# A change to a kernel

A Trainium2 kernel in raw Bass. Each change is traced through the code before it is run; then its result is given, and at the end why.

## The inputs

From the reference program:

~~~python
D_MODEL = 1024
BATCH = 1
SEQ = 256
DEPTH = 1
CHUNK = 64
N_PREV_CHUNKS = 8
HEAD_DIM = 64
N_HEADS_A = 8
REL_CLIP = 128
N_HEADS_B = 8
N_KV_B = 2
N_IDX_HEADS = 8
IDX_DIM = 64
TOPK_MAX = 256
Q_BLOCK = 128
ROPE_THETA = 500000.0
ROT_DIM = HEAD_DIM // 4
D_FF = 2816
EPS = 1e-6
WIDTH_A = N_HEADS_A * HEAD_DIM
WIDTH_B = N_HEADS_B * HEAD_DIM
WIDTH_KV_B = N_KV_B * HEAD_DIM
SPLIT_SIZES = (WIDTH_A, WIDTH_A, WIDTH_A,
               WIDTH_B, WIDTH_KV_B, WIDTH_KV_B,
               N_IDX_HEADS * IDX_DIM, IDX_DIM,
               N_IDX_HEADS,
               D_MODEL, D_MODEL)
D_IN = sum(SPLIT_SIZES)
DEPTH_2 = 4
N_MIXERS = 3
SB_HEADS = 16
SB_HEAD_DIM = D_MODEL // SB_HEADS
SB_Q_BLOCK = 128
CONV_WIDTH = 3
GLA_HEADS = 4
GLA_DK = D_MODEL // 2
GLA_DV = D_MODEL
GLA_DK_HEAD = GLA_DK // GLA_HEADS
GLA_DV_HEAD = GLA_DV // GLA_HEADS
GLA_GATE_RANK = 16
GLA_GATE_NORMALIZER = 16.0
GLA_CHUNK = 64
D_FF_2 = 4 * D_MODEL
RMS_EPS = 1e-6
_drawn_inputs = setup_inputs
def setup_inputs(seed=0):
    out = dict(first_inputs(seed))
    for name, value in second_inputs(seed + 1).items():
        if name != "x":
            out[name + "_2"] = value
    return out
def setup_inputs(seed=0):
    import zlib
    import numpy as np
    out = dict(_drawn_inputs(seed))
    spreads = {}
    factors = {'n3_g': 3.928, 'gla_b_gate_2': 3.127, 'gla_head_norm_2': 6.81}
    for name, (base, spread) in spreads.items():
        noise = np.random.default_rng([zlib.crc32(name.encode()), seed]).standard_normal(out[name].shape)
        drawn = base * np.exp(spread * noise) if base else spread * noise
        out[name] = __import__('jax').numpy.asarray(drawn.astype(out[name].dtype))
    for name, factor in factors.items():
        out[name] = (out[name] * factor).astype(out[name].dtype)
    return out
~~~

## The kernel

This version passes the check below. Parts that the changes do not touch are left out, as marked.

~~~python
from contextlib import ExitStack
import numpy as np
import concourse.bass as bass
from concourse import mybir
F32 = mybir.dt.float32
F32R = mybir.dt.float32r
ALU = mybir.AluOpType
ACT = mybir.ActivationFunctionType
AX_X = mybir.AxisListType.X
P = 128
SEQ = 256
NT = SEQ // P
D = 1024
KT = D // P
BANK = 512
PANELS = 4
PART = PANELS * BANK
EPS = 1e-6
FAR = -1.0e30
TAKEN = -3.0e38
FF1 = 2816
FF1_STEP = 256
# ... lines 23 to 27 left out
C_QB, C_QI, C_KB, C_KI, C_VB, C_WI = 0, 512, 1024, 1152, 1280, 1408
C_QA, C_KA, C_VA, C_GA, C_GB = 1536, 2048, 2560, 3072, 4096
PCOLS = 5120
ROPE_HEADS = 20
TOPK = 64
SPAN = 384
K_ID, K_ONES, K_GT, K_LT, K_LE, K_COS, K_SIN, KCOLS = 0, 128, 256, 384, 512, 576, 608, 640
ARENA = 6656
EXP_LN_SET = 6
QK_BANKS = {"mix_ab": 9, "mix_sb": 8, "mix_conv": 4, "mix_gla": 4}
def kind_is(stages, i, *kinds):
    return stages[i]["kind"] in kinds
def stage_list():
    st = []
    cnt = {}
    def add(kind, **kw):
        kw["kind"] = kind
        st.append(kw)
        return kw
    add("bound", add=None, final=False, turn=True)
    add("gated"); add("bound", add=0.5, final=False, turn=True)
    add("lin", doubles=5); add("mix_ab"); add("branch"); add("turn"); add("out")
    add("bound", add=1.0, final=False, turn=True)
    add("gated"); add("bound", add=0.5, final=True, turn=True)
    for layer in range(DEPTH2):
        add("lin", doubles=3)
        add(("mix_sb", "mix_conv", "mix_gla")[layer % 3])
        if layer % 3 == 2:
            add("turn")
        add("out"); add("bound", add="rms", final=False, turn=True)
        add("squared"); add("bound", add="rms", final=False, turn=layer < DEPTH2 - 1)
    add("store")
    run = {k: 0 for k in ("gain", "y", "xt", "x", "acc", "lin", "tr", "up", "sq", "gt", "chain",
                          "sb", "qk", "qka", "qkd", "rms", "ffn")}
    for s in st:
        s.update({"n_" + k: v for k, v in run.items()})
        kind = s["kind"]
        if kind in QK_BANKS:
# ... lines 66 to 68 left out
        if kind == "bound":
# ... lines 70 to 73 left out
            if s["add"] is not None:
                run["x"] += 1
            if s["final"]:
                run["gain"] += 1
                run["chain"] += NT
                run["x"] += 1
            if s["turn"]:
                run["gain"] += 1
                run["chain"] += 1
        if kind == "turn" or kind == "bound" and s["turn"]:
            run["tr"] += 1
            run["xt"] += 1
        if kind in ("branch", "mix_gla") or kind == "bound" and s["turn"]:
            run["y"] += 1
        if kind in ("mix_ab", "mix_sb", "mix_conv"):
            run["xt"] += 1
        if kind in ("out", "gated", "squared"):
            run["acc"] += 1
            run["ffn"] += kind != "out"
        if kind == "lin":
            run["lin"] += 2 * s["doubles"]
        elif kind == "mix_sb":
            run["sb"] += 1
        elif kind == "mix_gla":
            run["gain"] += 1
            run["chain"] += NT
        elif kind == "gated":
            run["up"] += FF1_ITERS
            run["gt"] += FF1_ITERS
        elif kind == "squared":
            run["up"] += FF2_ITERS
            run["sq"] += FF2_ITERS
    for before, s in zip(st, st[1:]):
        if before["kind"] == "turn" or before["kind"] == "bound" and before["turn"]:
            s["turns_here"] = before
    for i, s in enumerate(st):
        s["woven"] = st[i + 1] if kind_is(st, i, "lin") and kind_is(st, i + 1, "mix_conv", "mix_gla") else None
        s["norms"] = sum(b["kind"] == "bound" and b["turn"] for b in st[:i])
        s["xt"], s["xt_tr"] = s["n_xt"], s["n_tr"]
        s["y"] = s["n_y"] - (s["kind"] == "turn")
    return st, run
def constants():
    c = np.zeros((P, KCOLS), np.float32)
    p = np.arange(P)[:, None]
    f = np.arange(P)[None, :]
    c[:, K_ID:K_ID + P] = p == f
    c[:, K_ONES:K_ONES + P] = 1.0
    c[:, K_GT:K_GT + P] = p > f
    c[:, K_LT:K_LT + P] = p < f
    c[:, K_LE:K_LE + 64] = (p % 64) <= f[:, :64]
    inv = np.power(np.float32(500000.0), -np.arange(0, 16, 2, dtype=np.float32) / np.float32(16)).astype(np.float32)
    ang = (np.arange(SEQ, dtype=np.float32)[:, None] * inv[None, :]).astype(np.float32)
    cos = np.cos(ang).astype(np.float32).reshape(NT, P, 8)
    sin = np.sin(ang).astype(np.float32).reshape(NT, P, 8)
    for t in range(NT):
        c[:, K_COS + 16 * t:K_COS + 16 * t + 16] = np.concatenate([cos[t], cos[t]], 1)
        c[:, K_SIN + 16 * t:K_SIN + 16 * t + 16] = np.concatenate([-sin[t], sin[t]], 1)
    return c
def build(nc, x_in, w_parts, gains, const_in, bias_line, conv_w, gla_low, gla_up, gla_b, out):
    STAGES, TOTAL = stage_list()
    with ExitStack() as ctx:
        def sb(name, shape, dt=F32):
            return ctx.enter_context(nc.sbuf_tensor(name, shape, dt))
        def sem(name):
            return ctx.enter_context(nc.semaphore(name))
        raw = [sb(f"raw{s}", [P, PART]) for s in range(4)]
        whi = [sb(f"whi{s}", [P, PART], F32R) for s in range(4)]
        wlo = [sb(f"wlo{s}", [P, PART], F32R) for s in range(4)]
# ... lines 142 to 159 left out
        ps = ctx.enter_context(nc.psum_tensor("ps", [P, 8, BANK], F32))
        ident = const[:, K_ID:K_ID + P]
        Y = arena[:, 0:2048].rearrange("p (t d) -> p t d", t=NT)
        R = arena[:, 2048:3072].rearrange("p (t f) -> p t f", t=NT)
        H = arena[:, 3072:4096].rearrange("p (t f) -> p t f", t=NT)
        JUNK = [arena[:, 2048:3072], arena[:, 3072:4096]]
        SUM_NORM, FINAL_NORM, ROW_NORM = 0, 2, 4
        RS, NEG_RS = 7, 8
        EG = arena[:, 4096:4608].rearrange("p (t f) -> p t f", t=NT)
        BIAS = arena[:, 4608:6656].rearrange("p (h k) -> p h k", h=8)
        ROPE_A = arena[:, 3584:3904].rearrange("p (h e) -> p h e", e=16)
        ROPE_B = arena[:, 3904:4224].rearrange("p (h e) -> p h e", e=16)
        REL = [proj[:, 0, 0:384], proj[:, 0, 384:768]]
        IXS = proj[:, 0, 768:1152]
        MSK = proj[:, 1, 0:384]
        SC = [proj[:, 0, 1536:1920], proj[:, 0, 1920:2304], proj[:, 1, 384:768], proj[:, 1, 768:1152]]
        PTB = [proj[:, 1, 1536:1920], proj[:, 1, 1920:2304]] + REL
        spare = [arena[:, 4096 + SPAN * i:4096 + SPAN * (i + 1)] for i in range(6)]
        spare += [proj[:, t, 3072 + SPAN * i:3072 + SPAN * (i + 1)] for t in range(NT) for i in range(5)]
        SA, SN, SL, SW = spare[0:4], spare[4:8], spare[8:12], spare[12:16]
        B_BANKS = (1, 3, 4, 5)
        HT = arena[:, 2048:4112].rearrange("p (k n) -> p k n", k=KT)
        AC = arena[:, 4112:6160].rearrange("p (k n) -> p k n", k=KT)
        GQK = arena[:, 0:2048]
        GC = arena[:, 2048:3072]
        GL = arena[:, 3072:4096]
        GQX = arena[:, 4096:5120]
        GQI = arena[:, 5120:6144]
        LOW = arena[:, 6144:6400]
        SQUARES = arena[:, 6144:6400]
        WLOW_HI = hhi[:, 0, 0, :].rearrange("p (k n) -> p k n", n=16)
        WLOW_LO = hlo[:, 0, 0, :].rearrange("p (k n) -> p k n", n=16)
        EL = arena[:, 6400:6416]
        GKN = GQK[:, 0:1024]
        STATES = [GL, GC, proj[:, 0, 3072:4096]]
        UPDATE_BANKS = (6, 4, 6)
        GK = [proj[:, 0, 3072:3328], proj[:, 0, 3328:3840], proj[:, 0, 3840:4608], proj[:, 1, 3072:4096]]
        GKS = proj[:, 1, 4096:5120]
        GS = proj[:, 0, 4608:5120]
        def acc_tile(t):
            return ps[:, 2 * t:2 * t + 2, :].rearrange("p b n -> p (b n)")
# ... lines 201 to 241 left out
        dve_step = sem("dve_step")
# ... lines 243 to 293 left out
        state_ready = sem("state_ready")
        go_ready = sem("go_ready")
        swish_ready = sem("swish_ready")
        swish_done = sem("swish_done")
        out_done = sem("out_done")
        GAINS = TOTAL["gain"]
        def first_turned(index):
            return 1 if STAGES[index - 1]["kind"] == "mix_gla" else 0
        def last_down(down_slots):
            return [3] if down_slots == [2] else down_slots
        def more_weights(index):
            return any(s["kind"] in ("gated", "squared", "lin", "out", "branch") for s in STAGES[index + 1:])
        class Slots:
            def __init__(self):
                self.n = [0, 0, 0, 0]
            def take(self, s):
                self.n[s] += 1
                return self.n[s] - 1
        class Steps:
            def __init__(self, eng, s):
                self.eng, self.s, self.n = eng, s, 0
            def __call__(self, ins):
                self.n += 1
                ins.then_inc(self.s, 1)
                self.eng.wait_ge(self.s, self.n)
        block = ctx.enter_context(nc.Block())
        @block.sync
        def _(sp):
# ... lines 322 to 324 left out
            def load_part(s, part, n):
                if not isinstance(n, int) or n >= 1:
                    sp.wait_ge(lo_ready[s], n)
                sp.dma_start(raw[s][:], w_parts[bass.ds(part, 1), :, :].rearrange("a p n -> (a p) n")
                             ).then_inc(raw_in[s], 16)
            def load_parts(slot_ids):
                for s in slot_ids:
                    load_part(s, state["part"], slots.take(s))
                    state["part"] += 1
            def loop_parts(slot_ids, first, last):
                base, part0 = list(slots.n), state["part"]
                with sp.Fori(first, last) as i:
                    for j, s in enumerate(slot_ids):
                        load_part(s, (i - first) * len(slot_ids) + (part0 + j), (i - first) + base[s])
                for s in slot_ids:
                    slots.n[s] += last - first
                state["part"] += (last - first) * len(slot_ids)
            def load_gains(upto):
                while gains_sent[0] < min(upto, GAINS):
                    q = gains_sent[0]
                    if q >= 2:
                        sp.wait_ge(gain_used, q - 1)
                    sp.dma_start(gain[:, q % 2, :], gains[q:q + 1, :].to_broadcast([P, D])
                                 ).then_inc(gain_in[q % 2], 16)
                    gains_sent[0] += 1
            def load_ffn(down_slots, s, iters):
                load_parts([0, 1])
                load_parts([0, 1] + down_slots)
                load_gains(s["n_gain"] + 2)
                loop_parts([0, 1] + down_slots, 2, iters)
                load_parts(last_down(down_slots))
# ... lines 356 to 375 left out
        def _(act):
# ... lines 377 to 385 left out
            def split_hi(s, n):
                act.wait_ge(raw_in[s], (n + 1) * 16)
                if not isinstance(n, int) or n >= 1:
                    act.wait_ge(w_used[s], n)
                nc.scalar.activation(whi[s][:], raw[s][:], ACT.Copy).then_inc(hi_ready[s], 1)
            def split_next(ids):
                for s in ids:
                    split_hi(s, slots.take(s))
            def split_early(index):
                if more_weights(index):
                    split_next([0, 1])
            def sigmoid(g):
                step(nc.scalar.activation(g, g, ACT.Exp, scale=-1.0))
                step(nc.scalar.activation(g, g, ACT.Ln, bias=1.0))
                return nc.scalar.activation(g, g, ACT.Exp, scale=-1.0)
            def chain_log(st, c0, c1, chain):
                act.wait_ge(var_ready, chain + 1)
                nc.scalar.activation(st[:, 2, c0:c1], st[:, 1, c0:c1], ACT.Ln).then_inc(log_ready, 1)
                act.wait_ge(log_ready, chain + 1)
                nc.scalar.activation(st[:, 3, c0:c1], st[:, 2, c0:c1], ACT.Exp, scale=-0.5).then_inc(rs_ready, 1)
            def ffn(index, s, iters, gated):
                dslots = [2] if gated else [2, 3]
                up0 = s["n_up"]
                kt = 2 if gated else 4
                def hidden_hi(i):
                    act.wait_ge(ht_ready, i + (up0 + 1))
                    nc.scalar.activation(hhi[:, :, 0:kt, :], ps[:, 6:8, 0:kt * P].rearrange("p t (k n) -> p t k n", k=kt),
                                         ACT.Copy).then_inc(hhi_ready, 1)
                def activate(i, n1):
                    act.wait_ge(w_used[1], n1 + 1)
                    if gated:
                        if not isinstance(i, int) or i >= 1:
                            act.wait_ge(h_ready, i + up0)
                        for t in range(NT):
# ... lines 420 to 426 left out
                    else:
                        if not isinstance(i, int) or i >= 1:
                            act.wait_ge(h_ready, i + up0)
                        for t in range(NT):
# ... lines 431 to 433 left out
                def tile_sigmoid(t, done, after_exp, after_log):
                    after_exp(nc.scalar.activation(EG[:, t, :], ps[:, 4 + t, 0:FF1_STEP], ACT.Exp,
                                                   scale=stat[:, NEG_RS, ROW_NORM + t:ROW_NORM + t + 1]))
                    after_log(nc.scalar.activation(EG[:, t, :], EG[:, t, :], ACT.Ln, bias=1.0))
                    nc.scalar.activation(EG[:, t, :], EG[:, t, :], ACT.Exp, scale=-1.0).then_inc(done, 1)
                def body(i, n, after):
                    hidden_hi(i - 1)
                    for q in dslots:
                        split_hi(q, n[q])
                    after(0)
                    activate(i, n[1])
                    after(1)
# ... lines 446 to 461 left out
                def step_of(i, base):
                    n = {q: (i - 1) + base[q] for q in dslots}
                    n[1] = (i - 1) + (base[1] - 1)
                    body(i, n, lambda q: split_hi(q, (i - 1) + base[q]))
# ... lines 466 to 488 left out
            def lin(index, s):
                base = s["n_lin"]
                def evac(j, slot, n):
                    act.wait_ge(w_used[slot], n + 1)
                    for t in range(NT):
                        ins = nc.scalar.activation(proj[:, t, bass.ds(j * BANK, BANK)], ps[:, 3 + slot + t, :], ACT.Copy,
                                                   scale=stat[:, RS, ROW_NORM + t:ROW_NORM + t + 1])
                    ins.then_inc(lin_evac, 1)
                if s["woven"] is not None:
                    mix = s["woven"]
                    if mix["kind"] == "mix_gla":
                        act.wait_ge(small_sem, 64)
                        nc.scalar.activation(WLOW_HI, wlow[:], ACT.Copy).then_inc(wlow_hi_ready, 1)
# ... lines 502 to 531 left out
            def turned_hi(s, t, half):
                b = 2 * t + half
                act.wait_ge(tr_ready, 4 * s["xt_tr"] + b + 1)
                nc.scalar.activation(xhi[:, 4 * half:4 * half + 4, t * P:(t + 1) * P],
                                     ps[:, b, :].rearrange("p (k n) -> p k n", k=4), ACT.Copy).then_inc(xhi_ready, 1)
            def squares(t, col):
                return nc.scalar.activation(JUNK[t], x[:, t, :], ACT.Square, accum_out=stat[:, 0, col:col + 1])
            def bound(s):
# ... lines 540 to 542 left out
                    def first_tile(half):
                        if t == 1 and s["turn"]:
                            turned_hi(s, 0, half)
# ... lines 546 to 571 left out
                if s["turn"]:
                    for t in range(NT):
                        if s["add"] is not None:
                            act.wait_ge(x_ready, xs - (1 - t) * (1 + s["final"]))
                        else:
                            act.wait_ge(x_tile_in[t], 16)
# ... lines 578 to 584 left out
            def copy_t(base, b, scale=1.0, dst=None):
                act.wait_ge(qk_tr, base + b + 1)
                d = dst if dst is not None else arena[:, b * BANK:(b + 1) * BANK]
                return nc.scalar.activation(d, ps[:, b % 4, :], ACT.Copy, scale=scale).then_inc(qk_act, 1)
# ... lines 589 to 596 left out
                def exps(u):
                    act.wait_ge(nmax_ready, u + 1)
                    for t, (a, b) in enumerate(((256, 384), (0, 256))):
                        ins = nc.scalar.activation(SC[u % 4][:, a:b], SC[u % 4][:, a:b], ACT.Exp, scale=-1.0,
                                                   bias=unit_stat[:, 0, u % 4, t:t + 1],
                                                   accum_out=unit_stat[:, 1, u % 4, t:t + 1])
                    ins.then_inc(p_exp, 1)
                def pt_copy(u):
                    act.wait_ge(ptr_ready, u + 1)
                    if u >= 4:
                        act.wait_ge(pv_ready, u - 3)
                    nc.scalar.activation(PTB[u % 4], ps[:, 6 + u % 2, 0:SPAN], ACT.Copy).then_inc(pt_ready, 1)
                def o_hi(b):
                    act.wait_ge(pv_ready, 4 * b + 4)
                    nc.scalar.activation(xhi[:, 2 * b:2 * b + 2, :], ps[:, b, :].rearrange("p (k n) -> p k n", k=2),
                                         ACT.Copy).then_inc(xhi_ready, 1)
# ... lines 613 to 653 left out
            def sb_o_hi(u0, b):
                act.wait_ge(sbpv_ready, u0 + 4 * b + 4)
                nc.scalar.activation(xhi[:, 2 * b:2 * b + 2, :], ps[:, b, :].rearrange("p (k n) -> p k n", k=2),
                                     ACT.Copy).then_inc(xhi_ready, 1)
# ... lines 658 to 670 left out
            def mix_conv(s):
                for b in range(4):
                    act.wait_ge(conv_ready, b + 1)
                    nc.scalar.activation(xhi[:, 2 * b:2 * b + 2, :], AC[:, 2 * b:2 * b + 2, :], ACT.Copy).then_inc(xhi_ready, 1)
            def gla_aside(s, j):
# ... lines 676 to 688 left out
                elif j == 3:
# ... lines 690 to 697 left out
                    nc.scalar.activation(EL[:], EL[:], ACT.Exp).then_inc(gx_ready, 1)
            def mix_gla(s, turn):
                split_next([0, 1])
                act.wait_ge(lin_evac, s["n_lin"])
# ... lines 702 to 709 left out
                for t in range(NT):
                    act.wait_ge(go_ready, t + 1)
                    for h in range(4):
                        ins = nc.scalar.activation(SQUARES, acc_tile(t)[:, h * 256:(h + 1) * 256], ACT.Square,
# ... lines 714 to 751 left out
        def _(dve):
            slots = Slots()
            step = Steps(dve, dve_step)
            def split_lo(s, n):
                dve.wait_ge(hi_ready[s], n + 1)
                nc.vector.tensor_tensor(wlo[s][:], raw[s][:], whi[s][:].bitcast(F32), ALU.subtract).then_inc(lo_ready[s], 1)
            def split_next(ids):
                for s in ids:
                    split_lo(s, slots.take(s))
            def split_early(index):
                if more_weights(index):
                    split_next([0, 1])
            def rsqrt_chain(st, c0, c1, chain, width, halves=False):
                dve.wait_ge(sum_ready, chain + 1)
                if halves:
                    step(nc.vector.tensor_tensor(st[:, 0, c0:c1], st[:, 0, c0:c1], st[:, 9, c0:c1], ALU.add))
                nc.vector.tensor_scalar(st[:, 1, c0:c1], st[:, 0, c0:c1], 1.0 / width, EPS, ALU.mult, ALU.add
                                        ).then_inc(var_ready, 1)
                dve.wait_ge(rs_ready, chain + 1)
                step(nc.vector.tensor_tensor(st[:, 4, c0:c1], st[:, 3, c0:c1], st[:, 3, c0:c1], ALU.mult))
                step(nc.vector.tensor_tensor(st[:, 5, c0:c1], st[:, 4, c0:c1], st[:, 1, c0:c1], ALU.mult))
                step(nc.vector.tensor_scalar(st[:, 6, c0:c1], st[:, 5, c0:c1], -0.5, 1.5, ALU.mult, ALU.add))
                step(nc.vector.tensor_tensor(st[:, RS, c0:c1], st[:, 6, c0:c1], st[:, 3, c0:c1], ALU.mult))
            def wait_gain(q):
                dve.wait_ge(gain_in[q % 2], 16 * (q // 2 + 1))
            def turned_lo(s, t):
                for half in range(2):
                    dve.wait_ge(xhi_ready, 4 * s["xt"] + 2 * t + half + 1)
                    part = (slice(None), slice(4 * half, 4 * half + 4), slice(t * P, (t + 1) * P))
                    nc.vector.tensor_tensor(xlo[part], ps[:, 2 * t + half, :].rearrange("p (k n) -> p k n", k=4),
                                            xhi[part].bitcast(F32), ALU.subtract).then_inc(xlo_ready, 1)
# ... lines 783 to 805 left out
                    def plus_scaled_sum(cols):
                        return nc.vector.scalar_tensor_tensor(out=x[:, t, cols], in0=acc_tile(t)[:, cols], scalar=s["add"],
                                                              in1=x[:, t, cols], op0=ALU.mult, op1=ALU.add)
                    def plus_normed_sum(cols):
                        return nc.vector.scalar_tensor_tensor(out=x[:, t, cols], in0=Y[:, t, cols],
                                                              scalar=stat[:, RS, SUM_NORM + t:SUM_NORM + t + 1],
                                                              in1=x[:, t, cols], op0=ALU.mult, op1=ALU.add)
                    def normed(cols):
                        return nc.vector.scalar_tensor_tensor(out=x[:, t, cols], in0=x[:, t, cols],
                                                              scalar=stat[:, RS, FINAL_NORM + t:FINAL_NORM + t + 1],
                                                              in1=gain[:, q % 2, cols], op0=ALU.mult, op1=ALU.mult)
# ... lines 817 to 858 left out
                def hidden_lo(i):
                    dve.wait_ge(hhi_ready, i + (up0 + 1))
                    nc.vector.tensor_tensor(hlo[:, :, 0:kt, :], ps[:, 6:8, 0:kt * P].rearrange("p t (k n) -> p t k n", k=kt),
                                            hhi[:, :, 0:kt, :].bitcast(F32), ALU.subtract).then_inc(hlo_ready, 1)
                def gate_tile(t):
                    return nc.vector.scalar_tensor_tensor(out=R[:, t, 0:FF1_STEP], in0=ps[:, 4 + t, 0:FF1_STEP],
                                                          scalar=stat[:, RS, ROW_NORM + t:ROW_NORM + t + 1], in1=EG[:, t, :],
                                                          op0=ALU.mult, op1=ALU.mult)
                def up_times_gate(t):
                    return nc.vector.scalar_tensor_tensor(out=H[:, t, 0:FF1_STEP], in0=ps[:, 4 + t, FF1_STEP:2 * FF1_STEP],
                                                          scalar=stat[:, RS, ROW_NORM + t:ROW_NORM + t + 1],
                                                          in1=R[:, t, 0:FF1_STEP], op0=ALU.mult, op1=ALU.mult)
                def gate(i):
                    if not gated:
                        return
                    dve.wait_ge(sig_ready, i + (gt0 + 1))
                    for t in range(NT):
                        ins = gate_tile(t)
                    ins.then_inc(gact_ready, 1)
                    dve.wait_ge(gact_ready, i + (gt0 + 1))
                    for t in range(NT):
                        ins = up_times_gate(t)
                    ins.then_inc(h_ready, 1)
                def body(i, n, after):
                    hidden_lo(i - 1)
                    for q in dslots:
                        split_lo(q, n[q])
                    after(0)
                    gate(i)
                    after(1)
# ... lines 889 to 899 left out
                def step_of(i, base):
                    body(i, {q: (i - 1) + base[q] for q in dslots}, lambda q: split_lo(q, (i - 1) + base[q]))
# ... lines 902 to 949 left out
            def copy_t(base, b, scale=1.0, dst=None):
                dve.wait_ge(qk_tr, base + b + 1)
                d = dst if dst is not None else arena[:, b * BANK:(b + 1) * BANK]
                if scale == 1.0:
                    nc.vector.tensor_copy(d, ps[:, b % 4, :]).then_inc(qk_dve, 1)
                else:
                    nc.vector.tensor_scalar(d, ps[:, b % 4, :], scale, None, ALU.mult).then_inc(qk_dve, 1)
            def mixed_lo(s, b):
                dve.wait_ge(xhi_ready, 4 * s["n_xt"] + b + 1)
                nc.vector.tensor_tensor(xlo[:, 2 * b:2 * b + 2, :], ps[:, b, :].rearrange("p (k n) -> p k n", k=2),
                                        xhi[:, 2 * b:2 * b + 2, :].bitcast(F32), ALU.subtract).then_inc(xlo_ready, 1)
# ... lines 961 to 984 left out
                def top_round():
                    for t, (a, b) in enumerate(((256, 384), (0, 256))):
                        nc.vector.max(top8[:, t, :], IXS[:, a:b]).then_inc(dve_step, 1)
                        step.n += 1
                    for t, (a, b) in enumerate(((256, 384), (0, 256))):
                        dve.wait_ge(dve_step, step.n - 1 if t == 0 else step.n - 1)
                        nc.vector.match_replace(IXS[:, a:b], top8[:, t, :], IXS[:, a:b], TAKEN).then_inc(dve_step, 1)
                        step.n += 1
# ... lines 993 to 1006 left out
                def least(u):
                    dve.wait_ge(biased, u + 1)
                    nc.vector.tensor_reduce(unit_stat[:, 0, u % 4, 0:1], SC[u % 4][:, 256:384], AX_X, ALU.min)
                    nc.vector.tensor_reduce(unit_stat[:, 0, u % 4, 1:2], SC[u % 4][:, 0:256], AX_X, ALU.min
                                            ).then_inc(nmax_ready, 1)
# ... lines 1012 to 1044 left out
            def mix_sb(s):
# ... lines 1046 to 1049 left out
                for u in range(18):
# ... lines 1051 to 1060 left out
                    if 0 <= v < 16:
# ... lines 1062 to 1065 left out
                        nc.vector.tensor_tensor(SW[v % 4], SL[v % 4], ps[:, 6 + v % 2, 0:SPAN], ALU.subtract
                                                ).then_inc(arg_ready, 1)
                    if v >= 3 and (v - 3) % 4 == 3 and u < 18:
                        mixed_lo(s, (v - 3) // 4 - 0) if (v - 3) // 4 < 3 else None
                mixed_lo(s, 3)
            def conv_aside(s, j):
# ... lines 1072 to 1079 left out
                for pair in range(4):
                    for tap in (1, 2):
                        for k in (2 * pair, 2 * pair + 1):
# ... lines 1083 to 1087 left out
                            step.n += 1
                            if tap == 2 and k % 2 == 1:
                                continue
                            dve.wait_ge(dve_step, step.n - 1)
                dve.wait_ge(dve_step, step.n)
            def mix_conv(s):
                def pair_lo(b):
                    dve.wait_ge(xhi_ready, 4 * s["n_xt"] + b + 1)
                    nc.vector.tensor_tensor(xlo[:, 2 * b:2 * b + 2, :], AC[:, 2 * b:2 * b + 2, :],
                                            xhi[:, 2 * b:2 * b + 2, :].bitcast(F32), ALU.subtract).then_inc(xlo_ready, 1)
                for b in range(4):
                    dve.wait_ge(b_turned, b + 1)
                    nc.vector.tensor_tensor(AC[:, 2 * b:2 * b + 2, :], AC[:, 2 * b:2 * b + 2, :],
                                            ps[:, B_BANKS[b], :].rearrange("p (k n) -> p k n", k=2), ALU.mult).then_inc(conv_ready, 1)
                    if b >= 1:
                        pair_lo(b - 1)
                pair_lo(3)
            def gla_aside(s, j):
# ... lines 1106 to 1140 left out
                elif j == 4:
# ... lines 1142 to 1145 left out
                    for a in range(4):
# ... lines 1147 to 1149 left out
                        nc.vector.tensor_tensor(g, g, kt64[:, :, 0:w], ALU.mult).then_inc(qk_scaled, 1)
            def mix_gla(s, turn):
                split_next([0])
                dve.wait_ge(gs_ready, 1)
                for half in (0, 64):
                    for a in range(4):
# ... lines 1156 to 1159 left out
                        ins = nc.vector.tensor_tensor(o, i0, m, ALU.mult)
                        if not (half == 64 and a == 3):
                            step(ins)
                ins.then_inc(gs_sb, 1)
# ... lines 1164 to 1184 left out
                for t in range(NT):
# ... lines 1186 to 1188 left out
                    for h in range(4):
                        ins = nc.vector.scalar_tensor_tensor(
                            out=Y[:, t, h * 256:(h + 1) * 256], in0=acc_tile(t)[:, h * 256:(h + 1) * 256],
                            scalar=gstat[:, RS, 4 * t + h:4 * t + h + 1], in1=gain[:, q % 2, h * 256:(h + 1) * 256],
                            op0=ALU.mult, op1=ALU.mult)
                        if not (t == 1 and h == 3):
                            step(ins)
                    if t == 0:
# ... lines 1197 to 1203 left out
            for index, s in enumerate(STAGES):
# ... lines 1205 to 1225 left out
                elif kind == "mix_conv":
                    mix_conv(s)
                elif kind == "mix_gla":
                    mix_gla(s, STAGES[index + 1])
        @block.gpsimd
        def _(pool):
# ... lines 1232 to 1237 left out
            def squared(s):
                up0 = s["n_up"]
                def square(i):
                    pool.wait_ge(relu_ready, i + (s["n_sq"] + 1))
                    if not isinstance(i, int) or i >= 1:
                        pool.wait_ge(ht_ready, i + up0)
                    nc.gpsimd.tensor_tensor(H[:], R[:], R[:], ALU.mult).then_inc(h_ready, 1)
# ... lines 1245 to 1266 left out
            def mix_sb(s):
                u0 = 16 * s["n_sb"]
                causal = const[:, K_LT:K_LT + P].unsqueeze(1).to_broadcast([P, 2, P])
                def diagonal(buf):
                    return buf.rearrange("p (b n) -> p b n", n=P)[:, 0:3:2, :]
                for u in range(18):
# ... lines 1273 to 1276 left out
                    if v >= 0:
                        pool.wait_ge(w_exp, u0 + v + 1)
                        nc.gpsimd.tensor_tensor(diagonal(SW[v % 4]), diagonal(SW[v % 4]), causal, ALU.mult).then_inc(w_ready, 1)
            def mix_gla(s):
                pool.wait_ge(qk_act, s["n_qka"] + 2)
                pool.wait_ge(qk_dve, s["n_qkd"] + 2)
                pool.wait_ge(gx_ready, 1)
                nc.gpsimd.tensor_tensor(GQI, GQI, GQK[:, 0:1024], ALU.mult).then_inc(qk_pool, 1)
                pool.wait_ge(gx_ready, 7)
                nc.gpsimd.tensor_tensor(GKS, GKS, GQK[:, 1024:2048], ALU.mult).then_inc(qk_pool, 1)
                pool.wait_ge(swish_ready, 1)
                e = proj[:, :, 0:D]
                nc.gpsimd.tensor_tensor(e, e, proj[:, :, 2 * D:3 * D], ALU.mult).then_inc(swish_done, 1)
            for s in STAGES:
# ... lines 1291 to 1297 left out
                elif kind == "mix_conv":
                    pool.wait_ge(lin_evac, s["n_lin"] - 2)
                    for t in range(NT):
                        nc.gpsimd.tensor_tensor(proj[:, t, 0:D], proj[:, t, 0:D], proj[:, t, D:2 * D], ALU.mult
                                                ).then_inc(conv_in, 1)
                elif kind == "mix_gla":
                    mix_gla(s)
        @block.tensor
        def _(pe):
            slots = Slots()
            pe.wait_ge(const_sem, 16)
            def keep_clock(bank, n):
                for _ in range(n):
                    nc.tensor.transpose(ps[:, bank, SPAN:SPAN + P], ident, ident)
            def split_mm(out_ap, a_hi, a_lo, w_slot, panel, first, last):
                wh = whi[w_slot][:, panel * BANK:(panel + 1) * BANK]
                wl = wlo[w_slot][:, panel * BANK:(panel + 1) * BANK]
                nc.tensor.matmul(out_ap, a_hi, wh, start=first, stop=False)
                nc.tensor.matmul(out_ap, a_hi, wl, start=False, stop=False)
                return nc.tensor.matmul(out_ap, a_lo, wh, start=False, stop=last)
            def job(banks, slot_ids, n, pairs_of=None):
                for j, s in enumerate(slot_ids):
                    pe.wait_ge(lo_ready[s], n[s] + 1)
                    for kk in range(PANELS):
                        k = j * PANELS + kk
                        if pairs_of is not None and k % 2 == 0:
                            pe.wait_ge(xlo_ready, 4 * (pairs_of["n_xt"] - 1) + k // 2 + 1)
                        for t in range(NT):
                            ins = split_mm(ps[:, banks[t], :], xhi[:, k, t * P:(t + 1) * P], xlo[:, k, t * P:(t + 1) * P],
                                           s, kk, k == 0, k == KT - 1)
                    ins.then_inc(w_used[s], 1)
            def job_by_tile(s, banks, slot_ids, n, acc=False, tile_done=None):
                turn = s.get("turns_here") if slot_ids[0] == 0 else None
                for t in range(NT):
                    if turn is not None and t == 0:
                        turn_y(turn, 0)
                        keep_clock(6, 9)
                    for j, q in enumerate(slot_ids):
                        if t == 0:
                            pe.wait_ge(lo_ready[q], n[q] + 1)
                        for kk in range(PANELS):
                            k = j * PANELS + kk
                            if turn is not None and k % 4 == 0:
                                pe.wait_ge(xlo_ready, 4 * (s["n_xt"] - 1) + 2 * t + k // 4 + 1)
                            elif k == 0:
                                pe.wait_ge(xlo_ready, 4 * s["n_xt"])
                            ins = split_mm(ps[:, banks[t], :], xhi[:, k, t * P:(t + 1) * P], xlo[:, k, t * P:(t + 1) * P],
                                           q, kk, k == 0, k == KT - 1)
                            if turn is not None and t == 0 and k == 5:
                                turn_y(turn, 1)
                                keep_clock(6, 4)
                        if tile_done is not None and t == 0 and j == 1:
                            ins.then_inc(tile_done, 1)
                        if t == NT - 1 and not (acc and j == 1):
                            ins.then_inc(w_used[q], 1)
                    if acc:
                        ins.then_inc(acc_ready, 1)
                if acc:
                    pe.wait_ge(acc_ready, NT * (s["n_acc"] + 1))
                    pe.sem_inc(w_used[slot_ids[1]], 1)
            def wide(slot_ids, n, a_hi, a_lo, kt, first, last, bank0=0, last_sem=None):
                for j, s in enumerate(slot_ids):
                    pe.wait_ge(lo_ready[s], n[s] + 1)
                    for kk in range(2):
                        k = 2 * j + kk
                        for t in range(NT):
                            for c in range(2):
                                ins = split_mm(ps[:, bank0 + 2 * t + c, :], a_hi(t, k), a_lo(t, k), s, 2 * kk + c,
                                               first and k == 0, last and k == kt - 1)
                    ins.then_inc(w_used[s] if j + 1 < len(slot_ids) or last_sem is None else last_sem, 1)
            def ffn(s, iters, gated):
                dslots = [2] if gated else [2, 3]
                up0 = s["n_up"]
                kt = 2 if gated else 4
                def up(n):
                    job((4, 5), (0, 1), n)
                def down(i, n, first):
                    pe.wait_ge(hlo_ready, i + (up0 + 1))
                    wide(dslots, n, lambda t, k: hhi[:, t, k, :], lambda t, k: hlo[:, t, k, :], kt, first, False)
                def turn(i, last=False):
                    pe.wait_ge(h_ready, i + (up0 + 1))
                    for t in range(NT):
                        for k in range(kt):
                            ins = nc.tensor.transpose(ps[:, 6 + t, k * P:(k + 1) * P], H[:, t, k * P:(k + 1) * P], ident)
                        if last and t == 0:
                            ins.then_inc(ht_tile0, 1)
                    ins.then_inc(ht_ready, 1)
                ids = [0, 1] + dslots
                job_by_tile(s, (4, 5), (0, 1), {q: slots.take(q) for q in (0, 1)}, tile_done=up_tile0)
                keep_clock(6, 16)
                turn(0)
                n = {q: slots.take(q) for q in ids}
# ... lines 1390 to 1405 left out
                n = {q: slots.take(q) for q in dslots}
                keep_clock(4, 16)
                for t in range(NT):
                    if t == 0:
# ... lines 1410 to 1412 left out
                    for j, q in enumerate(dslots):
                        if t == 0:
                            pe.wait_ge(lo_ready[q], n[q] + 1)
                        for kk in range(2):
                            k = 2 * j + kk
                            for c in range(2):
                                ins = split_mm(ps[:, 2 * t + c, :], hhi[:, t, k, :], hlo[:, t, k, :], q, 2 * kk + c,
                                               False, k == kt - 1)
                        if t == NT - 1 and j + 1 < len(dslots):
                            ins.then_inc(w_used[q], 1)
                    ins.then_inc(acc_ready, 1)
                pe.wait_ge(acc_ready, NT * (s["n_acc"] + 1))
                pe.sem_inc(w_used[dslots[-1]], 1)
            def lin(s):
                base = s["n_lin"]
                def two(d, n, first):
                    for c in range(2):
                        if not first:
                            pe.wait_ge(lin_evac, d * 2 + (base + c - 1))
                        ids = (0, 1) if c == 0 else (2, 3)
                        if first and c == 0:
                            job_by_tile(s, (4, 5), ids, n)
                        else:
                            job((4 + 2 * c, 5 + 2 * c), ids, n)
                if s["woven"] is not None:
                    mix = s["woven"]
                    aside = conv_aside if mix["kind"] == "mix_conv" else gla_aside
                    for j in range(2 * s["doubles"]):
                        ids = (0, 1) if j % 2 == 0 else (2, 3)
                        n = {q: slots.take(q) for q in ids}
                        if j == 0:
                            job_by_tile(s, (4, 5), ids, n)
                        else:
                            if j >= 2:
                                pe.wait_ge(lin_evac, base + j - 1)
                            job((4 + 2 * (j % 2), 5 + 2 * (j % 2)), ids, n)
                        aside(mix, j)
                    return
                two(0, {q: slots.take(q) for q in range(4)}, True)
                n0 = list(slots.n)
                with pe.Fori(1, s["doubles"]) as d:
                    two(d, {q: (d - 1) + n0[q] for q in range(4)}, False)
                for q in range(4):
                    slots.n[q] += s["doubles"] - 1
            def out_layer(s, before):
                streamed = before in ("mix_conv", "mix_sb")
                first_pairs = 3 if before == "mix_sb" else 1
                if streamed:
                    pe.wait_ge(xlo_ready, 4 * (s["n_xt"] - 1) + first_pairs)
                    job((0, 2), (0, 1), {q: slots.take(q) for q in (0, 1)}, pairs_of=s)
                else:
                    job_by_tile(s, (0, 2), (0, 1), {q: slots.take(q) for q in (0, 1)})
                job_by_tile(s, (1, 3), (2, 3), {q: slots.take(q) for q in (2, 3)}, acc=True)
            def branch(s):
                pe.wait_ge(xlo_ready, 4 * (s["n_xt"] - 1) + 2)
                wide((0, 1), {q: slots.take(q) for q in (0, 1)}, lambda t, k: xhi[:, k, t * P:(t + 1) * P],
                     lambda t, k: xlo[:, k, t * P:(t + 1) * P], 4, True, True, bank0=4, last_sem=br_ready)
                pe.wait_ge(br_ready, 1)
                pe.sem_inc(w_used[1], 1)
                pe.wait_ge(xlo_ready, 4 * s["n_xt"])
                n = {q: slots.take(q) for q in (2, 3)}
                for t in range(NT):
                    for j, q in enumerate((2, 3)):
                        if t == 0:
                            pe.wait_ge(lo_ready[q], n[q] + 1)
                        for kk in range(2):
                            k = 4 + 2 * j + kk
                            for c in range(2):
                                ins = split_mm(ps[:, 2 * t + c, :], xhi[:, k, t * P:(t + 1) * P], xlo[:, k, t * P:(t + 1) * P],
                                               q, 2 * kk + c, k == 4, k == KT - 1)
                        if t == NT - 1 and j == 0:
                            ins.then_inc(w_used[q], 1)
                    ins.then_inc(br_tile, 1)
                pe.wait_ge(br_tile, NT)
                pe.sem_inc(w_used[3], 1)
            def turn_y(s, t):
                for half in range(2):
                    pe.wait_ge(y_ready, 4 * s["y"] + 2 * t + half + 1)
                    for k in range(4):
                        f = (4 * half + k) * P
                        ins = nc.tensor.transpose(ps[:, 2 * t + half, k * P:(k + 1) * P], Y[:, t, f:f + P], ident)
                    ins.then_inc(tr_ready, 1)
# ... lines 1495 to 1511 left out
            def wait_tiles(s, nb):
                pe.wait_ge(qk_act, s["n_qka"] + (nb + 1) // 2)
                pe.wait_ge(qk_dve, s["n_qkd"] + nb // 2)
            def tile_of(i):
                return arena[:, i * 256:(i + 1) * 256]
            def mix_ab(s):
                jobs0 = s["n_lin"] - 10
                columns = [P * j for j in range(10)] + [C_QA + P * j for j in range(8)]
                def before(b):
                    if b == 0:
                        pe.wait_ge(rope_done, NT)
                    if b == 5:
                        pe.wait_ge(lin_evac, jobs0 + 5)
                nb = turn_tiles(s, columns, before)
                wait_tiles(s, nb)
                def scores(bank, q, k, r):
                    qt, kt = tile_of(q)[64 * r:64 * r + 64, :], tile_of(k)[64 * r:64 * r + 64, :]
                    nc.tensor.matmul(ps[:, bank, 0:256], qt[:, P:2 * P], kt, start=True, stop=True)
                    return nc.tensor.matmul(ps[:, bank, 256:384], qt[:, 0:P], kt[:, 0:P], start=True, stop=True)
                pe.wait_ge(lin_evac, s["n_lin"])
                keep_clock(3, 6)
                for h in range(8):
                    if h >= 4:
                        pe.wait_ge(ix_relu, h - 3)
                        keep_clock(3, 2)
                    scores(4 + h % 4, 4 + h // 2, 9, h % 2).then_inc(ix_ready, 1)
                pe.wait_ge(ix_relu, 8)
                keep_clock(3, 8)
                for u in range(20):
                    if u < 16:
# ... lines 1542 to 1549 left out
                    if 0 <= v < 16:
                        bank = 6 + v % 2
                        if v >= 2:
                            pe.wait_ge(pt_ready, v - 1)
                        keep_clock(bank, 3)
                        pe.wait_ge(p_ready, 2 * v + 2)
                        nc.tensor.transpose(ps[:, bank, 0:128], SC[v % 4][:, 256:384], ident)
# ... lines 1557 to 1559 left out
                    if v < 0:
                        keep_clock(3, 10)
                    if v >= 0:
                        if v < 12:
                            keep_clock(3, 3)
                        pe.wait_ge(pt_ready, v + 1)
                        c = C_VA + 64 * v if v < 8 else C_VB + 64 * (v % 2)
# ... lines 1567 to 1571 left out
            def mix_sb(s):
# ... lines 1573 to 1576 left out
                pe.wait_ge(lin_evac, s["n_lin"])
                keep_clock(3, 4)
                gt, ones = const[:, K_GT:K_GT + P], const[:, K_ONES:K_ONES + P]
                for u in range(20):
                    if u < 16:
# ... lines 1582 to 1588 left out
                        if u < 2:
                            keep_clock(3, 10)
                    v = u - 2
                    if 0 <= v < 16:
# ... lines 1593 to 1608 left out
            def conv_aside(s, j):
                if j == 4:
                    pe.wait_ge(conv_in, NT)
                    turn_tiles(s, [P * k for k in range(8)])
            def mix_conv(s):
                wait_tiles(s, 4)
                for b in range(4):
                    if b % 2 == 0:
                        pe.wait_ge(lin_evac, s["n_lin"] - 1 + b // 2)
                    for j in range(2):
                        for t in range(NT):
                            c = 2 * D + (2 * b + j) * P
                            ins = nc.tensor.transpose(ps[:, B_BANKS[b], j * 256 + t * P:j * 256 + (t + 1) * P],
                                                      proj[:, t, c:c + P], ident)
                    ins.then_inc(b_turned, 1)
# ... lines 1624 to 1648 left out
            def mix_gla(s):
                pe.wait_ge(qk_scaled, 5)
                pe.wait_ge(lin_evac, s["n_lin"] - 1)
                for h in range(4):
                    for n in range(4):
# ... lines 1654 to 1658 left out
                        if n % 2 == 2 - 1:
                            keep_clock(5, 1)
                ins.then_inc(gs_ready, 1)
                pe.wait_ge(qk_pool, 2)
# ... lines 1663 to 1667 left out
                def head(n, h):
                    t, half = n // 2, 64 * (n % 2)
                    return (ps[half:half + 64, 2 * t + h // 2, (h % 2) * 256:(h % 2 + 1) * 256],
                            proj[half:half + 64, t, D + h * 256:D + (h + 1) * 256])
                def update(n):
                    half = 64 * (n % 2)
                    for h in range(4):
                        ins = nc.tensor.matmul(ps[:, UPDATE_BANKS[n] + h // 2, (h % 2) * 256:(h % 2 + 1) * 256],
                                               GKN[half:half + 64, (2 * h + n // 2) * P:(2 * h + n // 2 + 1) * P], head(n, h)[1],
                                               start=True, stop=True)
                    ins.then_inc(upd_ready, 1)
                def within(n):
                    half = 64 * (n % 2)
                    for h in range(4):
                        o, v = head(n, h)
                        nc.tensor.matmul(o, GS[half:half + 64, (2 * h + n // 2) * 64:(2 * h + n // 2 + 1) * 64], v,
                                         start=(h % 2 == 0), stop=(n == 0 and h % 2 == 1))
                def from_state(n):
                    pe.wait_ge(state_ready, n)
                    for h in range(4):
                        ins = nc.tensor.matmul(head(n, h)[0], GQI[:, (4 * h + n) * 64:(4 * h + n + 1) * 64],
                                               STATES[n - 1][:, h * 256:(h + 1) * 256], start=False, stop=(h % 2 == 1))
                    return ins
                wait_tiles(s, 4)
                keep_clock(5, 10)
                pe.wait_ge(kn_sb, 2)
                update(0)
                keep_clock(5, 6)
                pe.wait_ge(gs_sb, 1)
                within(0)
                update(1)
                within(1)
                pe.wait_ge(state_ready, 1)
                update(2)
                within(2)
                within(3)
                from_state(1).then_inc(go_ready, 1)
                from_state(2)
                from_state(3).then_inc(go_ready, 1)
            for index, s in enumerate(STAGES):
                kind = s["kind"]
                if kind == "gated":
                    ffn(s, FF1_ITERS, True)
                elif kind == "squared":
                    ffn(s, FF2_ITERS, False)
                elif kind == "lin":
                    lin(s)
                elif kind == "out":
                    out_layer(s, STAGES[index - 1]["kind"])
                elif kind == "branch":
                    branch(s)
                elif kind == "mix_ab":
                    mix_ab(s)
                elif kind == "mix_sb":
                    mix_sb(s)
                elif kind == "mix_conv":
                    mix_conv(s)
                elif kind == "mix_gla":
                    mix_gla(s)
def tall(w, cols):
    n = w.shape[1] // cols
    return w.reshape(2, PANELS, P, n, cols).transpose(3, 0, 2, 1, 4).reshape(n * 2, P, PANELS * cols)
def flat(w):
    return w.reshape(w.shape[0] // 256, 2, P, D).transpose(0, 2, 1, 3).reshape(-1, P, 2 * D)
def kernel(x, n1_g, ffn1_w_in, ffn1_w_out, n2_g, w_in, rel_bias, w_branch_a, w_branch_b, w_out, n3_g,
           ffn2_w_in, ffn2_w_out, nf_g, norm_gains_2, sb_w_qkv_2, sb_w_o_2, conv_w_in_2, conv_w_2,
           conv_w_out_2, gla_w_in_2, gla_w_gate_up_2, gla_b_gate_2, gla_head_norm_2, gla_w_o_2,
# ... lines 1735 to 1737 left out
    def up_ahead(u, d):
        both = np.concatenate([u[1:], d[:-1]], 1).reshape(-1, P, PART)
        return np.concatenate([u[0], both, d[-1]], 0)
    def gated_parts(wi, wo):
        gate, up = wi[:, :FF1], wi[:, FF1:]
        both = np.concatenate([gate.reshape(D, FF1_ITERS, 1, FF1_STEP), up.reshape(D, FF1_ITERS, 1, FF1_STEP)], 2)
        u = tall(both.reshape(D, FF1_ITERS * BANK), BANK).reshape(FF1_ITERS, 2, P, PART)
        return up_ahead(u, flat(wo).reshape(FF1_ITERS, 1, P, PART))
    def squared_parts(wi, wo):
        u = tall(wi, BANK).reshape(FF2_ITERS, 2, P, PART)
        return up_ahead(u, flat(wo).reshape(FF2_ITERS, 2, P, PART))
# ... lines 1749 to 1779 left out
    for name, a in arrays.items():
        a = np.ascontiguousarray(a)
        feeds["in_" + name] = a
        aps.append(nc.dram_tensor("in_" + name, a.shape, mybir.dt.from_np(a.dtype), kind="ExternalInput").ap())
    out = nc.dram_tensor("out_0", (SEQ, D), F32, kind="ExternalOutput").ap()
# ... lines 1785 to 1788 left out
~~~

## The check

Each version is built for the chip and then run in the instruction-level simulator with its race detector on. The run must end, and the outputs must be finite and agree with the reference within bounds. A version can fail by a data race, a semaphore race, a deadlock, NaN or inf, wrong values, a read of memory that it has not written, or a refusal by the build. The simulator fills memory that was never written with NaN and refuses most reads of bytes that still belong to an earlier tile. The race detector takes semaphore waits and drains, with what follows from them, as order. Queue order serves between TensorE's matmuls and transposes, except in the row-tile case below; on another engine it does not order a compute instruction's write after an earlier compute instruction's read, whatever the distance. It also counts as data races, when nothing orders them, two engines on one PSUM bank and 32-partition quadrant, reads included; two matmuls from different row tiles of one tiling mode into one bank and quadrant; and two Pool instructions in which different Q7 cores both read or both write the same 16 partitions, the cores being counted from each operand's start partition. A wait on an engine's compute instruction covers its earlier compute instructions. Most reads of SBUF or PSUM bytes last written under another tensor's name are refused, padding included.

## Change 1, to the kernel above

~~~diff
--- before.py
+++ after.py
@@ -108,6 +108,7 @@
             s["turns_here"] = before
     for i, s in enumerate(st):
         s["woven"] = st[i + 1] if kind_is(st, i, "lin") and kind_is(st, i + 1, "mix_conv", "mix_gla") else None
+        s["long_wait"] = i > 1 and (st[i - 1].get("final", False) or kind_is(st, i - 2, "mix_gla"))
         s["norms"] = sum(b["kind"] == "bound" and b["turn"] for b in st[:i])
         s["xt"], s["xt_tr"] = s["n_xt"], s["n_tr"]
         s["y"] = s["n_y"] - (s["kind"] == "turn")
@@ -1330,6 +1331,8 @@
                 turn = s.get("turns_here") if slot_ids[0] == 0 else None
                 for t in range(NT):
                     if turn is not None and t == 0:
+                        if s["long_wait"]:
+                            keep_clock(6, 16)
                         turn_y(turn, 0)
                         keep_clock(6, 9)
                     for j, q in enumerate(slot_ids):
@@ -1458,6 +1461,7 @@
                 streamed = before in ("mix_conv", "mix_sb")
                 first_pairs = 3 if before == "mix_sb" else 1
                 if streamed:
+                    keep_clock(6, 10)
                     pe.wait_ge(xlo_ready, 4 * (s["n_xt"] - 1) + first_pairs)
                     job((0, 2), (0, 1), {q: slots.take(q) for q in (0, 1)}, pairs_of=s)
                 else:
@@ -1700,8 +1704,8 @@
                 pe.wait_ge(state_ready, 1)
                 update(2)
                 within(2)
+                from_state(1).then_inc(go_ready, 1)
                 within(3)
-                from_state(1).then_inc(go_ready, 1)
                 from_state(2)
                 from_state(3).then_inc(go_ready, 1)
             for index, s in enumerate(STAGES):
~~~

### Trace

1. Hunks in order.
   - Hunk 1: adds a Python flag `s["long_wait"]` to each stage. It touches no memory.
   - Hunk 2: where `turn` is set and t == 0, `job_by_tile` issues `keep_clock(6, 16)` before `turn_y(turn, 0)` in flagged stages. This is 16 transposes into `ps[:, 6, 384:512]`.
   - Hunk 3: the streamed path of `out_layer` issues `keep_clock(6, 10)` before its `xlo_ready` wait. Same bank and columns.
   - Hunk 4: in `mix_gla`, `from_state(1).then_inc(go_ready, 1)` now precedes `within(3)`. It touches banks 0 to 3, GS, GQI and `go_ready`.

2. Which stages get the flag? `st[i - 1].get("final", False)` is true only after the bound with `final=True`, so it marks the first `lin` of the second model. `kind_is(st, i - 2, "mix_gla")` marks the `out` after `mix_gla`, `turn`. All callers of `job_by_tile` pass a stage dictionary, and the flag is set on every one. `i > 1` guards the index. In `out`, the second call has slot_ids (2, 3), so `turn` is None and nothing is added there.

3. Are the operands legal? `keep_clock` is defined above its users in the same tensor block. `ident` is const, and `pe.wait_ge(const_sem, 16)` stands first. Each write is 128 fp32 columns of one bank. Its result is not read.

4. First flagged stage, `lin` after the final bound. Does another engine still read bank 6 there?
   - The bank's earlier readers are `hidden_hi` (ACT) and `hidden_lo` (DVE) on `ps[:, 6:8, ...]` and, for the last down pass, ACT's and DVE's tile-by-tile reads of `ps[:, 6 + t, ...]`.
   - The closing lines that order the last down pass are partly left out. The printed matmuls there take `hhi[:, t, k, :]` and `hlo[:, t, k, :]`, the products of those very reads, so a PE order that makes those operands available also follows the reads.
   - PE then also waits on `acc_ready`.
   - The printed bound code reads `acc_tile`, banks 0 to 3. Dropping the cover of the `y_ready` wait therefore exposes no printed reader.

5. Second flagged stage, `out` after `mix_gla`. `UPDATE_BANKS = (6, 4, 6)`, so update(2) writes banks 6 and 7, and the next state is formed from it. Could that read still be running?
   - `from_state(3)` issues `pe.wait_ge(state_ready, 3)` and reads all of `STATES[2]`, which is built from update(2).
   - The DVE state lines are left out, but that data flow puts its read before the wait is met.
   - `keep_clock(6, 16)` follows on PE. ACT and DVE may at this time be reading `acc_tile(0)` or `acc_tile(1)`, banks 0 to 3. No bank is shared.

6. Hunk 3 after `mix_conv`.
   - Job j = 5 of the woven lin fills banks 6 and 7, and ACT evacuates them with `lin_evac`.
   - `mix_conv` at b = 2 waits `s["n_lin"] - 1 + 1`, the full count of all six evacuations, so the ACT read of bank 6 is over.
   - DVE then reads `B_BANKS` 1, 3, 4, 5. Bank 6 is idle.

7. Hunk 3 after `mix_sb`. DVE reads `ps[:, 6 + v % 2, 0:SPAN]` into `SW`; the last use of bank 6 is v = 14.
   - The chain is `arg_ready`, then `w_exp`, then Pool's `w_ready`. The weighted value matmul consumes `SW`.
   - PE's lines for that wait are left out, but those matmuls precede `out` and depend on that chain for v = 14 and 15.
   - Running `sb_o_hi` and `mixed_lo` read banks 0 to 3.
   - The ten transposes wait on nothing new, so no cycle forms.

8. Hunk 4, numbers. `head(1, h)`: t = 0, half = 64, banks 0 and 1, partitions 64 to 127. `head(3, h)`: banks 2 and 3, the same partitions.
   - Does the swap disturb accumulation bits? `within(3)` starts at h = 0 and h = 2, clearing quadrants 2 and 3 of banks 2 and 3 only. The PSUM page of the Trainium skill limits the clear to the bank and the quadrants written. `from_state(1)` accumulates on `within(1)` in banks 0 and 1, untouched.
   - `within(2)` is row tile 0 into partitions 0 to 63 and `within(3)` row tile 64 into partitions 64 to 127: different quadrants.

9. Does `go_ready >= 1` still cover what it should? Tile 0 needs `within(0)`, `within(1)` and `from_state(1)`, all earlier on PE. It no longer covers `within(3)`.
   - ACT then writes `SQUARES`, arena 6144:6400; DVE writes `Y[:, 0]`, arena 0:1024, which aliases GKN.
   - GKN's last reader is update(2), earlier than `from_state(1)`, so that stays covered.
   - `within(3)` reads GS, `proj[:, 0, 4608:5120]`, and V, `proj[64:128, 1, 1024:2048]`; the printed tile-0 writes miss both. Banks 2 and 3 are read only at `go_ready >= 2`, after `from_state(3)`.
   - `from_state(1)` waits `state_ready` 1, already passed before update(2). No hang.

10. Weighing: no printed line leaves a fault. The riskiest new access is `keep_clock(6, 16)` after `mix_gla`, closed by `pe.wait_ge(state_ready, n)` with n = 3. Left-out parts of `mix_sb` and `ffn` leave a small doubt. The forecast is a pass.

Verdict before the run: it passes the check (chance of passing: 92 in 100).

### Result

The version passed the check.

## Why change 1 passed

A near version failed with a data race:

~~~text
PsumBankConflict: PSUM bank conflict (core 0): PE WRITE(ps) and the earlier DVE READ(ps) both use PSUM bank 6, partitions 0-31, and nothing orders them: the earlier instruction is DVE instruction #283 and engine PE is only synchronized with DVE instructions through #279.
Prior Instruction I-3202 : DVE TensorTensor wait:S[dve_step]>=59 out=[dt.float32@arena_set+1024:[[6656, 128], [1, 1024]]] in=[dt.float32@ps_set+3072:[[4096, 128], [1, 1024]], dt.float32@proj_set+8192:[[10240, 128], [1, 1024]]] op=AluOpType.mult  update:S[dve_step]++1
[cut]
~~~

From that version to this one:

~~~diff
--- before.py
+++ after.py
@@ -109,4 +109,5 @@
     for i, s in enumerate(st):
         s["woven"] = st[i + 1] if kind_is(st, i, "lin") and kind_is(st, i + 1, "mix_conv", "mix_gla") else None
+        s["long_wait"] = i > 1 and (st[i - 1].get("final", False) or kind_is(st, i - 2, "mix_gla"))
         s["norms"] = sum(b["kind"] == "bound" and b["turn"] for b in st[:i])
         s["xt"], s["xt_tr"] = s["n_xt"], s["n_tr"]
@@ -1331,5 +1332,5 @@
                 for t in range(NT):
                     if turn is not None and t == 0:
-                        if turn["kind"] == "turn" or turn["final"]:
+                        if s["long_wait"]:
                             keep_clock(6, 16)
                         turn_y(turn, 0)
~~~

The place most easily broken is `keep_clock(6, 16)` standing ahead of `turn_y(turn, 0)`, because the `y_ready` wait inside `turn_y` has not yet been taken. Some earlier wait must already have finished every read of bank 6.

The line that keeps this right is `s["long_wait"] = i > 1 and (st[i - 1].get("final", False) or kind_is(st, i - 2, "mix_gla"))`. It admits two stages: the first `lin` after the final bound, and the `out` after `mix_gla`, `turn`. It leaves out the `out` after `branch`, `turn`, where `i - 2` is `branch`.

The near version tested `turn["kind"] == "turn" or turn["final"]`, which takes that third stage in. Its message names a DVE multiply of 1024 floats from PSUM offset 3072 (3072 / 512 = bank 6, running through bank 7) into arena offset 1024, which is `Y[:, 1]`. The other input, proj offset 8192 = 5120 + 3072, is tile 1 at `C_GA`. `branch` puts its first product in those banks with `bank0=4`, so the reader is likely the branch gating. PE was synchronized through DVE #279, short of #283.

In `mix_gla`, bank 6 last takes `update(2)`, and `from_state(3)` waits for `state_ready` 3 first. That a bank in one quadrant used by two unordered engines counts as a conflict comes from the check and the PSUM page.

The trace in hindsight. Steps 2 and 5 decided it: step 2 named the only two flagged stages, and step 5 closed the `mix_gla` one with `state_ready` at 3. The trace never said that the `out` after `branch` is excluded, and that exclusion is the boundary the near run exposes. Steps 4, 5 and 7 rested partly on left-out lines: the last down pass's waits, the DVE state lines and PE's wait for `w_ready`. The result settles those doubts for this simulator only; a run on a chip is not run.

To carry over. When clock-keeping writes to a PSUM bank move ahead of a wait, list every stage that the condition selects and find, for each, the bank's last reader on another engine and an earlier wait that covers it.
